# A change to a kernel

A Trainium2 kernel in raw Bass. Each change is traced through the code before it is run; then its result is given, and at the end why.

## The inputs

From the reference program:

~~~python
D_MODEL = 1024
BATCH = 1
SEQ = 512
DEPTH = 2
N_MIXERS = 2
N_LAYERS_A = (DEPTH + 1) // 2
N_LAYERS_B = DEPTH // 2
FOX_HEADS = 16
FOX_HEAD_DIM = D_MODEL // FOX_HEADS
Q_BLOCK = 128
FOX_IN = 4 * D_MODEL + FOX_HEADS
RET_HEADS = 4
RET_QK_DIM = D_MODEL // RET_HEADS
RET_V_DIM = 2 * D_MODEL // RET_HEADS
RET_CHUNK = 128
RET_IN = 2 * RET_HEADS * RET_QK_DIM + 2 * RET_HEADS * RET_V_DIM
N_GROUPS = 4
EXPERTS_PER_GROUP = 8
N_EXPERTS = N_GROUPS * EXPERTS_PER_GROUP
TOP_K = 2
EXPERT_FF = D_MODEL // 2
MOE_BLOCK = 128
EPS = 1e-6
NEG_INF = -1e30
ROPE_BASE = 10000.0
F32 = jnp.float32
GRID_W = 64
CTX_LEN = 256
ROPE_THETA = 10000.0
NORM_EPS = 1e-6
HEAD_DIM = 64
A_HEADS = 8
A_KV_HEADS = 2
A_WINDOW = 128
A_BLOCK = 128
B_HEADS = 8
B_Q_LORA = 384
B_KV_LORA = 256
B_NOPE = 64
B_ROPE = 32
B_V = 64
B_BLOCK = 128
C_HEADS = 16
C_KH = 8
C_KW = 16
A_WIDTH = A_HEADS * HEAD_DIM
A_KV_WIDTH = A_KV_HEADS * HEAD_DIM
B_WIDTH = B_HEADS * B_V
AB_MIX = A_WIDTH + B_WIDTH
def setup_inputs(seed=0):
    out = dict(first_inputs(seed))
    for name, value in second_inputs(seed + 1).items():
        if name != "x":
            out[name + "_2"] = value
    return out
def setup_inputs(seed=0):
    import zlib
    import numpy as np
    out = dict(_drawn_inputs(seed))
    spreads = {}
    factors = {'ret_gn_gain': 5.112,
     'norm_mix': 3.351,
     'router_group_b': 4.847,
     'router_expert_b': 5.041,
     'norm_final': 2.852,
     'ctx_2': 2.843,
     'ada_b_2': 7.329,
     'norm_g_2': 8.0,
     'a_sink_2': 8.0,
     'b_q_norm_g_2': 8.0,
     'b_w_uq_2': 4.763,
     'b_kv_norm_g_2': 8.0,
     'c_rpb_2': 7.887}
    for name, (base, spread) in spreads.items():
        noise = np.random.default_rng([zlib.crc32(name.encode()), seed]).standard_normal(out[name].shape)
        drawn = base * np.exp(spread * noise) if base else spread * noise
        out[name] = __import__('jax').numpy.asarray(drawn.astype(out[name].dtype))
    for name, factor in factors.items():
        out[name] = (out[name] * factor).astype(out[name].dtype)
    return out
~~~

## The kernel

This version passes the check below. Parts that the changes do not touch are left out, as marked.

~~~python
from contextlib import ExitStack
import numpy as np
import concourse.bass as bass
from concourse import mybir
F32 = mybir.dt.float32
U32 = mybir.dt.uint32
ALU = mybir.AluOpType
ACT = mybir.ActivationFunctionType
AXX = mybir.AxisListType.X
P = 128
D = 1024
KC = D // P
SEQ, CTX = 512, 256
NT, NCT = SEQ // P, CTX // P
# ... lines 15 to 93 left out
def build(nc, io):
    ctx = ExitStack()
    with ctx:
# ... lines 97 to 99 left out
        def sem(name):
            if name not in sems:
                sems[name] = ctx.enter_context(nc.semaphore(name))
            return sems[name]
        def dram(name, shape):
            return nc.dram_tensor(name, shape, F32, kind="Internal").ap()
        H = sb("H", [P, NT, D])
# ... lines 107 to 119 left out
        s2 = rt[:, 10, 0:64].rearrange("p (a b) -> p a b", a=4)
# ... lines 121 to 129 left out
        arena = sb("arena", [P, arena_f])
# ... lines 131 to 147 left out
        class Count:
            def __init__(self, name):
                self.sem, self.n = sem(name), 0
            def on(self, ins):
                self.n += 1
                ins.then_inc(self.sem, 1)
                return self.n
            def then(self, eng, ins):
                self.on(ins)
                eng.wait_ge(self.sem, self.n)
        dve_step = Count("dve_step")
        act_step = Count("act_step")
        w_ready = [sem(f"w_ready{i}") for i in range(RING)]
# ... lines 161 to 183 left out
        timeline = []
        done = {e: sem(f"done_{e}") for e in ("pe", "act", "dve", "pool")}
        class Stage:
            kind = None
            def __init__(self, tag):
# ... lines 189 to 191 left out
                timeline.append(self)
            def inline(self):
                timeline.remove(self)
                return self
            def s(self, name):
                return sem(f"{self.kind or self.tag}_{name}")
# ... lines 198 to 204 left out
            def pool(self, pool): pass
            def sp(self, sp): pass
        class Start(Stage):
# ... lines 208 to 222 left out
            def sp(self, sp):
                for t in range(NT):
                    sp.dma_start(H[:, t, :], io["x"][0, t * P:(t + 1) * P, :]).then_inc(self.s(f"rows{t}"), 16)
                    if t == 0:
                        sp.dma_start(cst[:, :], io["consts"]).then_inc(self.s("const"), 16)
        def clear_blocks(sp):
            sp.dma_start(HC[:, :, :], io["ctx_2"][0].rearrange("(t p) d -> p t d", p=P)).then_inc(sem("start_context"), 16)
            sp.wait_ge(sem("start_zero"), 1)
            for x, b0, b1 in ((xg_dram, SPARE // BR + NE, SPARE // BR + NE + EXTRA), (y_dram, 0, 2 * SEQ // BR + EXTRA)):
                x = x[b0 * BR:b1 * BR, :]
                n = x.shape[0] // P * P
                sp.dma_start(x[0:n].rearrange("(n p) d -> p n d", p=P),
                             Start.ZERO.unsqueeze(1).broadcast_to([P, n // P, D])).then_inc(sem("start_cleared"), 16)
                if n < x.shape[0]:
                    sp.dma_start(x[n:], Start.ZERO[0:x.shape[0] - n, :]).then_inc(sem("start_cleared"), 16)
        def blocks_cleared(eng):
            eng.wait_ge(sem("start_context"), 16)
            eng.wait_ge(sem("start_cleared"), 16 * 4)
# ... lines 241 to 314 left out
        class RawNorm(Stage):
# ... lines 316 to 324 left out
            def row(self, t):
                return H[:, t, :]
# ... lines 327 to 381 left out
            def act(self, act):
                even = range(0, NT, 2)
                for t in even:
                    i = act.activation(self.junks[0], H[:, t, :], ACT.Square, accum_out=st[:, 0, t:t + 1])
# ... lines 386 to 391 left out
            def dve(self, dve):
                for t in range(1, NT, 2):
                    dve_step.then(dve, dve.tensor_tensor_reduce(self.junks[1], H[:, t, :], H[:, t, :], 1.0, 0.0,
# ... lines 395 to 401 left out
        class FirstNorm(RawNorm):
            def act(self, act):
                for t in range(0, NT, 2):
                    act.wait_ge(sem(f"start_rows{t}"), 16)
                super().act(act)
            def dve(self, dve):
                for t in range(1, NT, 2):
                    dve.wait_ge(sem(f"start_rows{t}"), 16)
                dve.wait_ge(sem("start_const"), 16)
                super().dve(dve)
            def rows_there(self, pe, g):
                if g == 0:
                    pe.wait_ge(sem("start_const"), 16)
                for t in (2 * g, 2 * g + 1):
                    pe.wait_ge(sem(f"start_rows{t}"), 16)
        class Products(Stage):
# ... lines 418 to 423 left out
            def behind(self, norm):
                self.gate = norm.quarters()
                self.slack |= {(e, other): 1 for e in ("pe", "pool") for other in ("pe", "dve", "act")}
# ... lines 427 to 492 left out
            def pool(self, pool):
                self.drains(pool, "p")
# ... lines 495 to 665 left out
        class OutProj(Stage):
# ... lines 667 to 684 left out
            def row(self, t):
                return H[:, t, :] if t < NT else HC[:, t - NT, :]
# ... lines 687 to 729 left out
            def pool(self, pool):
                if self.layer is None:
                    return
                for n, (t, half) in enumerate(self.jobs()):
                    dst = self.row(t)[:, half * BANK:(half + 1) * BANK]
                    pool.wait_ge(self.s("added"), self.at("added") + n + 1)
                    pool.tensor_tensor(dst, self.tmp[:, n % 2, :], dst, ALU.add).then_inc(self.s("summed"), 1)
# ... lines 737 to 899 left out
        def seven_proj(tag, halves, w, layer):
# ... lines 901 to 920 left out
            for b in range(2):
# ... lines 922 to 932 left out
                def add(s, m, made, b=b):
                    dst = H[:, 2 * s:2 * s + 2, BANK * b + 256 * m:BANK * b + 256 * (m + 1)]
# ... lines 935 to 939 left out
        class LastProj(OutProj):
            Y, G, JUNK = region(4096, NT, D), region(8192, D), region(9216, D)
            def act(self, act):
                act.dma_start(self.G, io["final_g_2"].partition_broadcast(P)).then_inc(sem("last_gain"), 16)
                super().act(act)
                for t in range(NT):
                    act.wait_ge(self.s("summed"), self.at("summed") + 2 * t + 2)
                    if t:
                        act.wait_ge(sem("last_squared"), t)
                    act.activation(self.JUNK, H[:, t, :], ACT.Square, accum_out=st[:, 0, t:t + 1]).then_inc(sem("last_squared"), 1)
            def sp(self, sp):
                Weights.load(sp, self.unit)
                for t in range(NT):
                    sp.wait_ge(sem("last_made"), t + 1)
                    sp.dma_start(io["out"][0, t * P:(t + 1) * P, :], self.Y[:, t, :]).then_inc(sem("last_stored"), 16)
                sp.wait_ge(sem("last_stored"), 16 * NT)
            def made(self, dve, t):
                ms, tmp, y, r = (st[:, j, t:t + 1] for j in range(4))
                dve.wait_ge(sem("last_squared"), t + 1)
                dve_step.then(dve, dve.tensor_scalar(ms, ms, 1.0 / D, EPS, ALU.mult, ALU.add))
                root_of(dve, ms, y, tmp, r)
                dve.scalar_tensor_tensor(self.Y[:, t, :], H[:, t, :], r, self.G, ALU.mult, ALU.mult).then_inc(sem("last_made"), 1)
            def between(self, dve, n):
                if n == 0:
                    dve.wait_ge(sem("last_gain"), 16)
# ... lines 965 to 972 left out
        def route_weights(pool, layer):
            for dst, src in ((wr[:, :, 0:N_GROUPS], io["router_group_w"][layer].rearrange("(c p) g -> p c g", p=P)),
# ... lines 975 to 977 left out
                pool.dma_start(dst, src).then_inc(sem("route_loaded"), 16)
        class RouteProj(OutProj):
# ... lines 980 to 986 left out
            def r(self, name):
                return sem(f"route_{name}")
# ... lines 989 to 992 left out
            def pool(self, pool):
                pool.wait_ge(*self.n("loaded", 64))
                if self.l == 0:
                    blocks_cleared(pool)
                pool.wait_ge(*self.n("kept", 16 * 2))
                pool.wait_ge(*self.n("listed", 1))
                pool.memset(XT[:, :, :].rearrange("p c n -> p (c n)")[:, 0:2 * D], 0.0).then_inc(self.r("lists"), 1)
                pool.wait_ge(*self.n("lists", 2))
                self.experts.rows(pool, 1)
            def turn(self, pe, t):
# ... lines 1003 to 1005 left out
                for half in range(2):
                    for c in range(4):
                        i = pe.transpose(bank(self.free(half))[:, c * P:(c + 1) * P], H[:, t, (4 * half + c) * P:(4 * half + c + 1) * P], ident)
# ... lines 1009 to 1063 left out
            def first_rows(self, pe, t, c0, c1):
                pe.wait_ge(*self.n("first", t // 2 + 1))
                for c in range(c0, c1):
                    i = pe.matmul(psum[:, self.bank0 * BANK + c * P:self.bank0 * BANK + (c + 1) * P], H[:, t, c * P:(c + 1) * P],
# ... lines 1068 to 1078 left out
            def act(self, act):
                def square(t):
                    act.wait_ge(self.s("added"), self.at("added") + 2 * t + 2)
                    i = act.activation(self.rows[:, t, :], H[:, t, :], ACT.Square, accum_out=st[:, 0, t:t + 1])
# ... lines 1083 to 1089 left out
                def scale(g):
                    act.wait_ge(*self.n("rstd", g + 1))
                    act.wait_ge(*self.n("squared", 2 * g + 2))
                    for t in range(2 * g, 2 * g + 2):
                        act.activation(self.rows[:, t, :], H[:, t, :], ACT.Copy, scale=st[:, 3, t:t + 1]).then_inc(self.r("rowed"), 1)
# ... lines 1095 to 1203 left out
            def dve(self, dve):
                def step(i):
                    dve_step.then(dve, i)
                def add(n):
                    t, half = self.jobs()[n]
                    dst = H[:, t, half * BANK:(half + 1) * BANK]
# ... lines 1210 to 1308 left out
        class ContextWeights:
            units, value, per, freed = [], [], [0, 0], {}
            loaded = [sem("context_w0"), sem("context_w1")]
# ... lines 1312 to 1348 left out
        class ContextLane(Stage):
# ... lines 1350 to 1369 left out
            def norm_act(self, act, rows, junk):
                act_step.then(act, act.activation(junk, HC[:, 0, :], ACT.Square, accum_out=s2[:, 0, 0:1]))
                act.activation(junk, HC[:, 1, :], ACT.Square, accum_out=s2[:, 0, 1:2]).then_inc(self.norm.s("squares"), 1)
                act.wait_ge(*self.norm.till("rstd", 1))
                act.activation(rows[:, 0, :], HC[:, 0, :], ACT.Copy, scale=s2[:, 3, 0:1]).then_inc(self.norm.s("rows_a"), 1)
# ... lines 1375 to 1382 left out
            def norm_dve(self, dve, rows):
                ms, y, t, r = (s2[:, j, 0:2] for j in (0, 1, 2, 3))
# ... lines 1385 to 1388 left out
                dve.tensor_scalar(rows[:, 1, :], HC[:, 1, :], s2[:, 3, 1:2], None, ALU.mult).then_inc(self.norm.s("rows_v"), 1)
# ... lines 1390 to 1408 left out
        class ContextMixing(ContextLane):
# ... lines 1410 to 1492 left out
            def lora_act(self, act):
                self.latent.all_taken(act)
                for t in range(NCT):
                    act_step.then(act, act.activation(self.LJUNK, self.CQ[t], ACT.Square, accum_out=s2[:, 0, 4 + t:5 + t]))
                    i = act.activation(self.LJUNK[:, 0:KV_LORA], self.CKV[:, t, :], ACT.Square, accum_out=s2[:, 0, 6 + t:7 + t])
# ... lines 1498 to 1501 left out
                for t in range(NCT):
                    act.activation(self.CKV[:, t, :], self.CKV[:, t, :], ACT.Copy, scale=s2[:, 3, 6 + t:7 + t]).then_inc(self.lora.s("rows_a"), 1)
# ... lines 1504 to 1513 left out
            def lora_dve(self, dve):
                dve.wait_ge(*self.lora.till("squares", 1))
                for j, width in ((4, Q_LORA), (6, KV_LORA)):
                    ms = s2[:, 0, j:j + 2]
                    dve_step.then(dve, dve.tensor_scalar(ms, ms, 1.0 / width, EPS, ALU.mult, ALU.add))
                root_of(dve, *(s2[:, j, 4:8] for j in (0, 1, 2, 3)))
                dve.nop().then_inc(self.lora.s("rstd"), 1)
                for t in range(NCT):
                    dve.tensor_scalar(self.CQ[t], self.CQ[t], s2[:, 3, 4 + t:5 + t], None, ALU.mult).then_inc(self.lora.s("rows_v"), 1)
# ... lines 1523 to 1709 left out
            def stored(self, act):
                act.wait_ge(self.s("kept"), 16 * 7)
        class ContextValues(ContextLane):
# ... lines 1713 to 1762 left out
            def act(self, act, e, part):
# ... lines 1764 to 1774 left out
                if e == 16:
                    act.wait_ge(*self.norm.till("rows_a", 1))
                    act.dma_start(HC[:, 0, :], io["norm_final"].partition_broadcast(P)).then_inc(sem("second_gain"), 16)
# ... lines 1778 to 1799 left out
            def stored(self, act):
                act.wait_ge(self.s("kept"), 32)
        class Experts(Stage):
# ... lines 1803 to 1808 left out
            def __init__(self, tag, layer, after, route, lane):
                super().__init__(tag)
                self.lane = lane
# ... lines 1812 to 1834 left out
            def s(self, name):
                return sem(f"{self.tag if name[:2] == 'x_' else self.kind}_{name}")
# ... lines 1837 to 1855 left out
            def sp(self, sp):
# ... lines 1857 to 1872 left out
                for e in (NE - LATE - 2, NE - LATE - 1):
                    sp.wait_ge(*self.stored(e))
# ... lines 1875 to 1893 left out
            def result(self, pool, e):
                pool.wait_ge(self.s("y"), self.at("y") + e + 1)
                at = bass.IndirectOffsetOnAxis(ap=lists[:, e:e + 1], axis=0)
                pool.indirect_dma_start(self.y_halves, at, self.Y[e % 2], None, bounds_check=4 * SEQ - 1, oob_is_err=False)\
                    .then_inc(self.s(f"stored{e % 2}"), 16)
            def stored(self, e):
                name = f"stored{e % 2}"
                return self.s(name), self.at(name) + 16 * (e // 2 + 1)
# ... lines 1902 to 1930 left out
            def pe(self, pe):
# ... lines 1932 to 1943 left out
                for e in range(NE):
# ... lines 1945 to 1957 left out
                    self.lane.pe(pe, e, 0)
                    pe.wait_ge(self.s("h"), self.at("h") + e + 1)
                    self.turn_h(pe).then_inc(self.s("h_turned"), 1)
                    self.lane.pe(pe, e, 1)
# ... lines 1962 to 2007 left out
            def collect_early(self, dve):
                for t in range(NT):
                    dve.wait_ge(self.s(f"got{t}"), self.at(f"got{t}") + 16)
                    for k in range(2):
                        i = dve.scalar_tensor_tensor(H[:, t, :], self.YG[:, t, k, :], self.route.EARLY_GATES[:, k, t:t + 1], H[:, t, :],
# ... lines 2013 to 2015 left out
            def late_sum(self, dve, t):
                dve.wait_ge(self.s("late_weighed"), self.at("late_weighed") + t + 1)
                dve.tensor_tensor(H[:, t, :], psum[:, self.SUMS[t] * BANK:(self.SUMS[t] + 2) * BANK], H[:, t, :], ALU.add)\
# ... lines 2019 to 2034 left out
            def dve(self, dve):
                for e in range(NE):
# ... lines 2037 to 2042 left out
                    self.lane.dve(dve, e, 0)
# ... lines 2044 to 2047 left out
                    self.lane.dve(dve, e, 1)
# ... lines 2049 to 2065 left out
            def act(self, act):
                def result(e):
                    act.wait_ge(self.s("downed"), self.at("downed") + e + 1)
                    if e >= 2:
                        act.wait_ge(*self.stored(e - 2))
                    act.activation(self.Y[e % 2], bank(5), ACT.Copy).then_inc(self.s("y"), 1)
                for e in range(NE):
# ... lines 2073 to 2076 left out
                    self.lane.act(act, e, 0)
                    self.lane.act(act, e, 1)
# ... lines 2079 to 2082 left out
                for half in range(2):
                    act.wait_ge(*self.stored(NE - LATE - 2 + half))
                    act.activation(self.Y[half], bank(self.LATE_BANKS[half]), ACT.Copy).then_inc(self.s("y"), 1)
                self.lane.finished(act)
# ... lines 2087 to 2100 left out
            def pool(self, pool):
                self.lane.first_weights(pool)
                for e in range(NE):
                    if e % 2 and e // 2 + 2 < NE // 2:
                        pool.wait_ge(self.s("turned"), self.at("turned") + e // 2 + 1)
                        self.rows(pool, e // 2 + 2)
                    if 0 < e <= NE - LATE:
                        self.result(pool, e - 1)
                    self.lane.next_weights(pool, e)
                self.lane.weights_used(pool)
                n = pool.value_load(ovn[0:1, 0:1], min_val=0, max_val=EXTRA)
                with pool.If(n > 0):
                    pool.dma_start(self.route.rows, x_dram.rearrange("(p t) d -> p t d", t=NT)).then_inc(self.s("x_scattered"), 16)
                    pool.wait_ge(self.s("x_scattered"), 16)
                    for t in range(NT):
                        for k in range(2):
                            pool.indirect_dma_start(xg_dram, bass.IndirectOffsetOnAxis(ap=top8i[:, 1, t, k:k + 1], axis=0),
                                                    self.route.rows[:, t, :], None).then_inc(self.s("x_scattered"), 16)
                    pool.wait_ge(self.s("x_scattered"), 16 * (2 * NT + 1))
                    pool.wait_ge(self.s("x_done"), 1)
                    pool.wait_ge(*self.summed(NT))
                    for n, (t, k) in enumerate((t, k) for t in range(NT) for k in range(2)):
                        late = bass.IndirectOffsetOnAxis(ap=didx[:, k, t:t + 1], axis=0)
                        row = self.route.rows[:, n % 4, :]
                        pool.indirect_dma_start(row, None, y_dram, late, bounds_check=2 * SEQ + EXTRA * BR - 1, oob_is_err=False)\
                            .then_inc(self.s("x_scattered"), 16)
                        pool.wait_ge(self.s("x_scattered"), 16 * (2 * NT + 1 + n + 1))
                        pool.tensor_scalar(row, row, self.route.OVER_GATES[:, k, t:t + 1], None, ALU.mult).then_inc(self.s("x_done"), 1)
                        pool.wait_ge(self.s("x_done"), 2 * n + 2)
                        pool.tensor_tensor(H[:, t, :], row, H[:, t, :], ALU.add).then_inc(self.s("x_done"), 1)
                        pool.wait_ge(self.s("x_done"), 2 * n + 3)
        class CombineNorm(RawNorm):
            JUNK = region(3 * NT * D, D)
            def __init__(self, tag, experts):
                super().__init__(tag, gain_cols(V_MIX + KC), diag=2 * NT * D)
                self.experts, self.lane = experts, experts.lane
                self.slack = {(e, other): 1 for e in ("pe", "dve", "act") for other in ("pe", "dve", "act")}
            def totals(self):
                return dict(super().totals(), squares=NT)
            def rows_there(self, pe, g):
                pe.wait_ge(*self.experts.summed(2 * g + 2))
            def act(self, act):
                for t in range(NT):
                    act.wait_ge(*self.experts.summed(t + 1))
                    if t:
                        act.wait_ge(self.s("squares"), self.at("squares") + t)
                    act.activation(self.JUNK, H[:, t, :], ACT.Square, accum_out=st[:, 0, t:t + 1]).then_inc(self.s("squares"), 1)
                self.take_turned(act)
                self.lane.stored(act)
            def dve(self, dve):
                ms, t_, y, r = (st[:, j, 0:NT] for j in range(4))
                dve.wait_ge(self.s("squares"), self.at("squares") + NT)
                dve_step.then(dve, dve.tensor_scalar(ms, ms, 1.0 / D, EPS, ALU.mult, ALU.add))
                root_of(dve, ms, y, t_, r)
                self.diagonals(dve, r)
                self.scale_columns(dve)
        class CombineNorms(RawNorm):
            Z = region(2 * NT * D, NT, D)
            G, JUNK = HC[:, 0, :], region(13312, D)
            one, two = slice(0, NT), slice(NT, 2 * NT)
            def __init__(self, tag, experts):
                super().__init__(tag, lambda c: amod[:, 0, c, 0:1], lambda c: modc[:, 0, c, 0:1], diag=NT * D)
                self.experts, self.lane = experts, experts.lane
                self.slack = {(e, other): 1 for e in ("pe", "dve", "act") for other in ("pe", "dve", "act")}
            def totals(self):
                return dict(super().totals(), squares=2 * NT, rows_v=NT)
            def row(self, t):
                return self.Z[:, t, :]
            def rows_there(self, pe, g):
                pe.wait_ge(self.s("rows_v"), self.at("rows_v") + 2 * g + 2)
            def act(self, act):
                for k in range(2):
                    for t in range(NT):
                        n = NT * k + t
                        act.wait_ge(*((self.s("rows_v"), self.at("rows_v") + t + 1) if k else self.experts.summed(t + 1)))
                        if n:
                            act.wait_ge(self.s("squares"), self.at("squares") + n)
                        act.activation(self.JUNK, (self.Z if k else H)[:, t, :], ACT.Square, accum_out=s2[:, 0, n:n + 1])\
                            .then_inc(self.s("squares"), 1)
                self.take_turned(act)
                self.add_shift(act)
                self.lane.stored(act)
            def dve(self, dve):
                dve.wait_ge(sem("second_gain"), 16)
                for t in range(NT):
                    dve.wait_ge(*self.experts.summed(t + 1))
                    dve.tensor_tensor(self.Z[:, t, :], H[:, t, :], self.G, ALU.mult).then_inc(self.s("rows_v"), 1)
                dve.wait_ge(self.s("squares"), self.at("squares") + 2 * NT)
                ms, both = s2[:, 0, self.one], s2[:, 0, self.two]
                dve_step.then(dve, dve.tensor_scalar(ms, ms, 1.0 / D, EPS, ALU.mult, ALU.add))
                dve_step.then(dve, dve.tensor_scalar(s2[:, 1, self.two], ms, EPS, None, ALU.mult))
                dve_step.then(dve, dve.scalar_tensor_tensor(both, both, 1.0 / D, s2[:, 1, self.two], ALU.mult, ALU.add))
                root_of(dve, both, s2[:, 2, self.two], s2[:, 1, self.two], s2[:, 3, self.one])
                self.diagonals(dve, s2[:, 3, self.one])
# ... lines 2195 to 2202 stand in the diff
        class FoxProducts(Products):
            def __init__(self, tag, half, z, c, nc_, tmp, QT, KT):
                super().__init__(tag)
                self.half, self.z, self.c, self.nc_, self.tmp, self.QT, self.KT = half, z, c, nc_, tmp, QT, KT
                self.us, self.lead = (), 0
            def ds(self, name):
                return sem(f"decay_{name}")
            def sp(self, sp):
                for u in self.us:
                    Weights.load(sp, u)
                if not self.half:
                    clear_blocks(sp)
            def pool(self, pool):
                self.pool_sums(pool)
                pool.memset(self.QT[64:66, :, :], 1.0).then_inc(self.ds("ones"), 1)
                pool.memset(self.KT[64:66, :, :], 1.0).then_inc(self.ds("ones"), 1)
                pool.wait_ge(self.ds("ones"), 2 * self.half + 2)
                if not self.half:
                    pool.wait_ge(self.ds("cum"), 1)
                for h in range(8):
                    g = 8 * self.half + h
                    pool.dma_start(self.QT[64:65, h, :], self.c[g:g + 1, :]).then_inc(self.ds("laid"), 16)
                    pool.dma_start(self.KT[65:66, h, :], self.nc_[g:g + 1, :]).then_inc(self.ds("laid"), 16)
                if self.half:
                    route_weights(pool, 0)
                pool.wait_ge(self.ds("laid"), 16 * 16 * (self.half + 1))
            def dve(self, dve):
                if not self.half:
                    self.drains(dve, "v", 0, self.lead)
                    z, c, tmp = self.z[0:FOX_H], self.c[0:FOX_H], self.tmp[0:FOX_H]
                    self.taken(dve, self.jobs[self.lead - 1])
                    dve.scalar_tensor_tensor(tmp, z, -1.0, z, ALU.mult, ALU.max).then_inc(self.ds("abs"), 1)
                    dve.wait_ge(self.ds("log"), 2)
                    dve_step.then(dve, dve.scalar_tensor_tensor(tmp, z, 0.0, tmp, ALU.min, ALU.subtract))
                    dve_step.then(dve, dve.memset(z, 1.0))
                    dve_step.then(dve, dve.tensor_tensor_scan(c, z, tmp, 0.0, ALU.mult, ALU.add))
                    dve.tensor_scalar(self.nc_[0:FOX_H], c, -1.0, None, ALU.mult).then_inc(self.ds("cum"), 1)
                self.drains(dve, "v", self.lead)
            def act(self, act):
                if not self.half:
                    tmp = self.tmp[0:FOX_H]
                    self.drains(act, "a", 0, self.lead)
                    act.wait_ge(self.ds("abs"), 1)
                    act.activation(tmp, tmp, ACT.Exp, scale=-1.0).then_inc(self.ds("log"), 1)
                    act.wait_ge(self.ds("log"), 1)
                    act.activation(tmp, tmp, ACT.Ln, bias=1.0).then_inc(self.ds("log"), 1)
                self.drains(act, "a", self.lead)
        def use_units(stage, *us):
            def sp(eng):
                for u in us:
                    Weights.load(eng, u)
            stage.sp = sp
        def loads(stage, *pairs):
            def pool(eng):
                for dst, src in pairs:
                    eng.dma_start(dst, src).then_inc(stage.s("small"), 16)
                stage.pool_sums(eng)
                eng.wait_ge(stage.s("small"), stage.at("small") + 16 * len(pairs))
            stage.pool = pool
# ... lines 2262 to 2272 stand in the diff
        def gain_cols(at):
            return lambda c: cols[:, at + c:at + c + 1]
        M_ROWS = XT[:, 0, SEQ:SEQ + 2 * P].rearrange("p (a b) -> p a b", a=2)
        def modulation(p, unit, layer, q):
            x = M_ROWS[:, q % 2, :]
            def fill(pe, ps):
                w = Weights.view(unit, 0, KC, 512)
                for c in range(KC):
                    for g in range(4):
                        i = pe.matmul(ps[0][32 * g:32 * g + 32, 0:P], cmod[:, c, :], w[:, c, g * P:(g + 1) * P],
                                      start=(c == 0), stop=(c == KC - 1))
                return i
            rows = p.job("v", fill, lambda dve, ps: dve.tensor_copy(x, ps[0][:, 0:P]), units=(unit,), release=(1,))
            def take(dve, ps):
                b = adab[:, 24 * layer + 4 * q:24 * layer + 4 * q + 4].unsqueeze(2).broadcast_to([P, 4, 2])
                both = ps[0][:, 0:P].rearrange("p (g r) -> p g r", g=4)[:, :, 0:2]
                m = dve.tensor_tensor(modc[:, layer, 4 * q:4 * q + 4, :], both, b, ALU.add)
                if q != 3:
                    return m
                dve_step.then(dve, m)
                g = cols[:, V_NG + KC * layer:V_NG + KC * (layer + 1)].unsqueeze(2).broadcast_to([P, KC, 2])
                return dve.scalar_tensor_tensor(amod[:, layer], modc[:, layer, 8:16, :], 1.0, g, ALU.add, ALU.mult)
            return lambda: p.job("v", turn([x]), take, after=[rows])
        def fox():
            QT, KT = region(12288, 8, SEQ), region(16384, 8, SEQ)
            V, GT = region(20480, NT, 512), region(22528, 4, SEQ)
            c, nc_, z, tmp = (region(24576 + 512 * i, SEQ) for i in range(4))
            bf = rt[:, 11, 16:17]
            norm = FirstNorm("n0", gain_cols(V_MIX))
            norm.slack = {(e, other): 1 for e in ("pe", "act", "dve", "pool") for other in done}
            w = io["fox_w_in"][0]
            def small(pool):
                pool.dma_start(wr[:, :, 0:FOX_H], w[:, 4 * D:4 * D + FOX_H].rearrange("(c p) g -> p c g", p=P)).then_inc(sem("forget_w"), 16)
                pool.dma_start(bf[0:FOX_H], io["fox_b_f"][0].unsqueeze(1)).then_inc(sem("forget_w"), 16)
                pool.wait_ge(sem("forget_w"), 32)
            norm.pool = small
            quads = [region(1024 * a, 4, 256) for a in range(6)]
            sevens = Sevens(quads[0:4], quads[4], quads[5])
            for g in range(2):
                p = FoxProducts(f"fox{g}", g, z, c, nc_, tmp, QT, KT)
                us, ms = [], []
                for i in range(4):
                    us.append(Weights.add((0, KC, 512, w[:, D * i + 512 * g:D * i + 512 * (g + 1)])))
                    if i < 3:
                        ms.append(Weights.add((0, KC, 512, io["ada_w_2"][0][:, 512 * (3 * g + i):512 * (3 * g + i + 1)])))
                p.us = [u for pair in zip(us, ms) for u in pair] + us[3:]
                if not g:
                    p.behind(norm)
                sevens.begin(p).weight_sums(us[0], tokens=True, eng="v" if g else "p")
                def forget(p=p):
                    def fill(pe, ps):
                        pe.wait_ge(*p.gate[3])
                        for k in range(KC):
                            i = pe.matmul(ps[0][0:FOX_H, :], wr[:, k, 0:FOX_H], XT[:, k, 0:SEQ], start=(k == 0), stop=(k == KC - 1))
                        return i
                    p.job("v", fill, lambda eng, ps: eng.tensor_scalar(z[0:FOX_H], ps[0][0:FOX_H, :], bf[0:FOX_H], None, ALU.add))
                    p.lead = len(p.jobs)
                for i, (dst, scale) in enumerate(((QT, DH ** -0.5), (KT, None))):
                    def out(s, m, dst=dst):
                        return [(dst[0:64, 4 * m + hh:4 * m + hh + 3:2, 256 * s:256 * (s + 1)], lambda x, hh=hh: x[64 * hh:64 * (hh + 1)])
                                for hh in range(2)]
                    sevens.unit(us[i], False, out, scale=scale, then=lambda u=us[i + 1]: sevens.weight_sums(u), lead=(i == 0),
                                early=forget if i == g == 0 else None)
                    if i:
                        turned()
                    turned = modulation(p, ms[i], 0, 3 * g + i)
# ... lines 2339 to 2351 left out
        def place(tag):
            return next(k for k, stage in enumerate(timeline) if stage.tag == tag)
# ... lines 2354 to 2358 left out
        def moe(layer, after):
            route = next(stage for stage in timeline if stage.tag == ("fo1", "ro3")[layer])
            lane = ContextValues("late", 1) if layer else ContextMixing("early", 0)
            experts = Experts(f"ex{layer}", layer, after, route, lane.inline())
# ... lines 2363 to 2425 left out
            def pool(self, pool):
                for i in range(NT):
                    pool.wait_ge(self.s("normed"), self.at("normed") + i + 1)
                    pool.tensor_tensor(R_Y[:, i, :], R_Y[:, i, :], R_G[:, i, :], ALU.mult).then_inc(self.s("gated"), 1)
# ... lines 2430 to 2436 left out
        def retention():
# ... lines 2438 to 2459 left out
            for h in range(RET_H):
# ... lines 2461 to 2470 left out
                if h == 0:
                    loads(p, (R_ROT, io["rot"]), (R_DEC, io["decay"]))
                    sevens.split += (qk[0],)
                    p.behind(next(x for x in timeline if x.tag == "cb0"))
                    sevens.begin(p).weight_sums(qk[0], tokens=True, eng="p")
                    queries_keys(p, qk[0], (p.s("small"), p.at("small") + 32), lambda: sevens.weight_sums(uv), True)
                else:
                    sevens.begin(p).weight_sums(uv)
                if last:
                    p.pool = lambda pool: route_weights(pool, 1)
                if modulated:
                    turned = modulation(p, m0, 1, 0)
                sevens.unit(uv, True, whole(R_V), then=lambda: sevens.weight_sums(ug), lead=(h > 0))
                if modulated:
                    turned()
                    turned = modulation(p, m1, 1, 1)
                sevens.unit(ug, True, whole(R_G), func=ACT.Silu)
                if modulated:
                    turned()
                    modulation(p, m2, 1, 2)()
                inner = Products(f"rq{h}", width=4).inline()
                if not last:
                    qk = qk_unit(h + 1)
                    use_units(inner, qk)
                    sevens.split += (qk,)
                    sevens.begin(inner).weight_sums(qk)
                    lead = len(inner.jobs)
                    queries_keys(inner, qk)
                    first = sevens.middle
                else:
                    lead = 0
                    ms = [modulation_unit(3 + i) for i in range(3)]
                    use_units(inner, *ms)
                    turned = None
                    for i, m in enumerate(ms):
                        then = modulation(inner, m, 1, 3 + i)
                        if turned:
                            turned()
                        turned = then
                    turned()
                    first = len(inner.jobs)
                r = Retain(f"rn{h}", h, inner, lead, first)
                u = Weights.add((0, 4, D, io["ret_w_out"][0][512 * h:512 * (h + 1), :]))
                where = dict(bank0=4, ready=r.laid())
                o = RouteProj("ro3", 1, u, 4, R_YT, **where) if last else OutProj(f"ro{h}", u, 4, R_YT, NT, **where)
                o.slack = {("pe", "dve"): 1}
                use_units(o, u)
        def mod_norms(layer):
            RawNorm(f"m{layer}", lambda c: amod[:, layer, c, 0:1], lambda c: modc[:, layer, c, 0:1], diag=18432)
        def tok_T(p, us, at, k, n, cs, x, dst, take_of, eng, ctx_too=True, release=False):
            p.job(eng, mm_T(us, at, k, n, cs, x, 0, SEQ), take_of(dst[:, 0:SEQ]), units=(us,),
                  release=(1,) if release and not ctx_too else ())
            if ctx_too:
                p.job(eng, mm_T(us, at, k, n, cs, x, SEQ, CTX), take_of(dst[:, SEQ:SEQ + CTX]), units=(us,),
                      release=(1,) if release else ())
        ZT_A, ZT_B = region(9216, 4, SEQ), region(24000, 4, SEQ)
        def mixer_a():
            QT, KT = region(12288, 8, SEQ), region(18432, 2, SEQ)
            V, ZT = region(19968, NTA, P), ZT_A
            QR, KR, TMP = region(0, NT, 512), region(2048, NT, P), region(2560, 4, 256)
            QSUM = region(17408, 2, 256)
            w = io["ab_in_w_2"][0]
            sevens = Sevens([region(3584 + 1024 * a, 4, 256) for a in range(4)], region(20736, 4, 256), region(21760, 4, 256))
            p = FetchingProducts("pa")
            p.pairs = *((KT[DH:P, g, 0:CTX], context_k_a[g * DH:(g + 1) * DH, :]) for g in range(2)), (V[:, NT:NTA, :], context_v_a)
            uq = Weights.add((0, KC, 512, w[:, 0:512]))
            uk = Weights.add((0, KC, 256, w[:, 512:768]))
# ... lines 2538 to 2544 stand in the diff
                    pend.pop(0)()
            def turn_pairs(dve, s, m, sums, plus):
                if plus is not None:
                    dve_step.then(dve, dve.tensor_tensor(QSUM, sums, plus, ALU.add))
                    sums = QSUM
                pairs = lambda x: x.rearrange("p t (h i two) -> p t h i two", h=4, two=2)
                tab = lambda at: cst[:, at + 64 * s:at + 64 * (s + 1)].rearrange("p (t i) -> p t i", t=2).unsqueeze(2).broadcast_to([P, 2, 4, 32])
                tmp = [TMP[:, j, :].rearrange("p (t h i) -> p t h i", t=2, h=4) for j in range(4)]
                x, dst = pairs(sums), pairs(QR[:, 2 * s:2 * s + 2, 256 * m:256 * (m + 1)])
                dve.tensor_tensor(tmp[0], x[:, :, :, :, 0], tab(C_COSA), ALU.mult)
                dve.tensor_tensor(tmp[1], x[:, :, :, :, 1], tab(C_SINA), ALU.mult)
                dve.tensor_tensor(tmp[2], x[:, :, :, :, 0], tab(C_SINA), ALU.mult)
                dve_step.then(dve, dve.tensor_tensor(tmp[3], x[:, :, :, :, 1], tab(C_COSA), ALU.mult))
                dve.tensor_tensor(dst[:, :, :, :, 0], tmp[0], tmp[1], ALU.subtract)
                return dve.tensor_tensor(dst[:, :, :, :, 1], tmp[2], tmp[3], ALU.add)
            quarters = {}
            sevens.begin(p).weight_sums(uq, tokens=True, eng="p")
            sevens.unit(uq, True, hook=turn_pairs, post=lambda s, m, job: quarters.update({(s, m): job}),
                        then=lambda: sevens.weight_sums(uz), lead=True)
            for t in range(NT):
                def later(t=t):
                    def take(eng, ps):
                        for half in range(2):
                            for hh in range(2):
                                src = ps[0][hh * DH:(hh + 1) * DH, :].rearrange("p (c t) -> p c t", c=4)
                                i = eng.activation(QT[half * DH:(half + 1) * DH, hh:8:2, t * P:(t + 1) * P],
                                                   src, ACT.Copy, scale=DH ** -0.5)
                        return i
                    return p.job("a", turn([QR[:, t, c * P:(c + 1) * P] for c in range(4)]), take,
                                 after=[quarters[t // 2, 0], quarters[t // 2, 1]])
                pend.append(later)
            for t in range(NT):
                cos = cst[:, C_COSA + 32 * t:C_COSA + 32 * (t + 1)]
                sin = cst[:, C_SINA + 32 * t:C_SINA + 32 * (t + 1)]
                kr = KR[:, t, :]
                def take(dve, ps, t=t, kr=kr, cos=cos, sin=sin):
                    dve.tensor_copy(V[:, t, :], ps[0][:, P:2 * P])
                    return rope_rows(kr.rearrange("p (h i two) -> p h i two", h=2, two=2),
                                     lambda ps: ps[0][:, 0:P].rearrange("p (h i two) -> p h i two", h=2, two=2),
                                     cos, sin, 2, 32, [TMP[:, j, 0:64].rearrange("p (h i) -> p h i", h=2) for j in range(4)])(dve, ps)
                made = p.job("v", mm_R(uk, 0, KC, 256, 0, 256, XT, t), take, units=(uk,), release=(1,) if t == NT - 1 else (), scratch=True)
                def later(t=t, kr=kr, made=made):
                    def take(act, ps):
                        for g in range(2):
                            i = act.activation(KT[0:DH, g, t * P:(t + 1) * P], ps[0][g * DH:(g + 1) * DH, 0:P], ACT.Copy)
                        return i
                    return p.job("a", turn([kr]), take, after=[made])
                pend.append(later)
                flush(NT)
            def rows_scaled(eng):
                eng.wait_ge(*p.till("fetched", 16 * len(p.pairs)))
            sevens.unit(uz, False, turned_whole(ZT), func=ACT.Silu, when=rows_scaled)
            flush(0)
            near = lambda i: [k for k in (i + 1, i - 1) if 0 <= k < NT]
            edge = lambda i: 384 - len(near(i)) * P
            def scores(h, i):
                q, g = QT[:, h, i * P:(i + 1) * P], h // 4
                k = lambda j: KT[0:DH, g, j * P:(j + 1) * P]
                return [(512, 768, q[DH:P], KT[DH:P, g, 0:CTX]),
                        *((edge(i) + j * P, edge(i) + (j + 1) * P, q[0:DH], k(n)) for j, n in enumerate([*near(i), i]))]
            def masks(i):
                at = C_CAUSAL if i < NT - 1 else C_ANTI
                return edge(i), cst[:, at:at + 384 - edge(i)]
            Sinks("aa", 8, NT, lambda i: (edge(i), 769), scores, lambda i: [*near(i), i, NT, NT + 1],
                  lambda h, kt: V[:, kt, (h // 4) * DH:(h // 4 + 1) * DH], lambda q: ZT[:, q, 0:SEQ], add=masks)
        class LoraNorms(Stage):
# ... lines 2611 to 2621 left out
            def act(self, act):
                for i, (k, t) in enumerate(self.items):
                    rows, dst, at, width = self.sides[k]
                    self.p.taken(act, self.p.latents[k][t])
                    ins = act.activation(self.JUNK[:, 0:width], rows[:, t, :], ACT.Square, accum_out=s2[:, 0, i:i + 1])
# ... lines 2627 to 2636 left out
            def dve(self, dve):
                for k in range(2):
                    rows, dst, at, width = self.sides[k]
                    w = slice(NT * k, NT * (k + 1))
                    ms, y0, y, r = (s2[:, j, w] for j in range(4))
# ... lines 2642 to 2644 left out
                    for t in range(NT):
                        dve.tensor_scalar(rows[:, t, :], rows[:, t, :], s2[:, 3, NT * k + t:NT * k + t + 1], None, ALU.mult)\
# ... lines 2647 to 2661 left out
        class LoraProducts(Products):
            norms, latents, rest = None, None, 0
            def pe(self, pe):
                super().pe(pe)
                self.norms.pe(pe)
            def act(self, act):
                self.drains(act, "a", 0, self.rest)
                self.norms.act(act)
                self.drains(act, "a", self.rest)
                self.norms.out_act(act)
            def dve(self, dve):
                self.drains(dve, "v", 0, self.rest)
                self.norms.dve(dve)
                self.drains(dve, "v", self.rest)
                self.norms.out_dve(dve)
        def mixer_b():
# ... lines 2678 to 2710 left out
            p.norms = LoraNorms("bn", p, ((CQ, cqT, V_BQ, Q_LORA), (CKV, ckvT, V_BKV, KV_LORA))).inline()
# ... lines 2712 to 2776 left out
            def pool(self, pool):
                for pair in range(1, self.heads // 2 - 1):
                    pool.wait_ge(self.s("max"), self.at("max") + 2 * NT * pair)
                    for h in range(2 * pair + 2, 2 * pair + 4):
                        self.load(pool, h)
                    self.band(pool, range(2 * pair + 2, 2 * pair + 4))
# ... lines 2783 to 2790 left out
            def pool(self, pool):
                for h in range(4):
                    self.neighbours.load(pool, h)
                super().pool(pool)
                self.neighbours.band(pool, range(4))
        def mixer_c():
            w = io["c_in_w_2"][0]
            sevens = Sevens([region(18432 + 1024 * a, 4, 256) for a in range(4)], region(0, 4, 256), region(1024, 4, 256))
            for g in range(2):
# ... lines 2800 to 2822 left out
                if not g:
                    p.behind(next(x for x in timeline if x.tag == "m1"))
# ... lines 2825 to 2848 left out
        n_stage = len(timeline)
        def run(eng, what):
            for k, stage in enumerate(timeline):
# ... lines 2852 to 2858 left out
        def _(sp):
            for stage in timeline:
# ... lines 2861 to 2887 left out
~~~

## The check

Each version is built for the chip and then run in the instruction-level simulator with its race detector on. The run must end, and the outputs must be finite and agree with the reference within bounds. A version can fail by a data race, a semaphore race, a deadlock, NaN or inf, wrong values, a read of memory that it has not written, or a refusal by the build. The simulator fills memory that was never written with NaN and refuses most reads of bytes that still belong to an earlier tile.

## Change 1, to the kernel above

~~~diff
--- before.py
+++ after.py
@@ -2195,8 +2195,7 @@
                 root_of(dve, ms, s2[:, 2, self.one], s2[:, 3, self.two], s2[:, 1, self.one])
                 dve.nop().then_inc(sem("first_root"), 1)
                 self.scale_columns(dve)
-            def pool(self, pool):
-                self.lane.stored(pool)
+            def scale_rows(self, pool):
                 pool.wait_ge(sem("first_root"), 1)
                 for t in range(NT):
                     pool.tensor_scalar(H[:, t, :], self.Z[:, t, :], s2[:, 1, t:t + 1], None, ALU.mult)
@@ -2262,11 +2261,16 @@
             stage.small = 16 * len(pairs)
         class FetchingProducts(Products):
             pairs = ()
+            norms = None
             def pool(self, pool):
+                if self.norms:
+                    self.norms.lane.stored(pool)
                 self.pool_sums(pool)
                 pool.wait_ge(done["act"], place(self.tag))
                 for dst, src in self.pairs:
                     pool.dma_start(dst, src).then_inc(self.s("fetched"), 16)
+                if self.norms:
+                    self.norms.scale_rows(pool)
                 pool.wait_ge(*self.till("fetched", 16 * len(self.pairs)))
             def totals(self):
                 return dict(super().totals(), fetched=16 * len(self.pairs))
@@ -2538,7 +2542,8 @@
             uz = Weights.add((0, KC, 512, w[:, 768:1280]))
             use_units(p, uq, uk, uz)
             p.slack = {(e, "pool"): 1 for e in ("pe", "act", "dve")}
-            p.behind(next(x for x in timeline if x.tag == "cb1"))
+            p.norms = next(x for x in timeline if x.tag == "cb1")
+            p.behind(p.norms)
             pend = []
             def flush(n):
                 while len(pend) > n:
~~~

### Trace

1. The hunks in order.
   - Hunk 1: `CombineNorms.pool` becomes `scale_rows`. It drops `self.lane.stored(pool)` and keeps the wait on `first_root` and four `pool.tensor_scalar` from Z and `s2[:, 1, t]` into H.
   - Hunk 2: `FetchingProducts.pool` calls `lane.stored` first, then `pool_sums`, the wait on `done["act"]`, the DMAs that increment `fetched`, then `scale_rows`, then the wait on `fetched`.
   - Hunk 3: stage "pa" gets `p.norms`, the "cb1" stage. `behind` receives the same object as before.

2. Hunk 1, operands. `pool.tensor_scalar(H[:, t, :], self.Z[:, t, :], s2[:, 1, t:t + 1], ...)` is unchanged: SBUF only, which GpSimd may touch. `s2[:, 1, one]` is the result of the second `root_of`. It precedes `dve.nop().then_inc(sem("first_root"), 1)`, and `pool.wait_ge(sem("first_root"), 1)` still stands before the reads. The producer side of the moved reads is unchanged.

3. Hunk 2, can Pool hang? `lane.stored` waits for `kept` at 32, from the expert stage's lane. `done["act"]` at `place("pa")` needs Act through cb1. Act in cb1 needs Z from DVE and the H sums, neither of which waits for cb1's Pool body on a printed line. `first_root` comes from DVE in cb1. No cycle shows.

4. Hunk 2, H. Could Pool overwrite H while cb1 still reads it? Act squares H for `n` 0 to 3, and DVE multiplies H into Z. `wait_ge(self.s("squares"), ... + 2 * NT)` puts all eight squares before the roots, hence before `first_root`. DVE's own reads are complete too, since `rows_v` feeds the later squares. This closes.

5. Hunk 2, Z, the source that must stay intact until Pool has read it. `Z = region(2 * NT * D, NT, D)` starts at 8192, four rows of 1024:
   - t=0: 8192–9216
   - t=1: 9216–10240
   - t=2: 10240–11264
   - t=3: 11264–12288

   The writers in "pa" are QR 0–2048, KR 2048–2560, TMP 2560–3584, quads 3584–7680, QT from 12288, QSUM 17408, KT 18432, V 19968, and the last two quads from 20736. All miss Z. `ZT = ZT_A = region(9216, 4, SEQ)` is 9216–11264, exactly Z rows 1 and 2.

6. What orders the ZT write after Pool's read of Z? ZT is written by `sevens.unit(uz, False, turned_whole(ZT), func=ACT.Silu, when=rows_scaled)`, and `rows_scaled` is `eng.wait_ge(*p.till("fetched", 16 * len(p.pairs)))`. There are three pairs: two KT halves and V, so the target is 48 above the stage base.
   - Before: Pool ran the four scalings in cb1, then issued the three DMAs in pa, so `fetched` could grow only once Pool had gone past the scalings.
   - After: the loop issues all three DMAs first, then calls `scale_rows`. `fetched` reaches 48 from the DMAs alone, with Pool possibly before t=0.

   The wait now says nothing about the scaling.

7. Could another wait cover it? `p.slack = {(e, "pool"): 1 for e in ("pe", "act", "dve")}` lets Act enter pa without the preceding stage's Pool count. In any case the scaling is now in pa's own Pool body, whose completion cannot be counted until the body ends. `pool_sums` comes before `scale_rows`, so a dependency on weight sums does not cover it. The four tensor operations increment nothing. Pool's last wait on `fetched` orders Pool behind the DMAs, not Act behind Pool. The Trainium architecture page of the Trainium skill states that engines run in parallel and are ordered only by semaphores. The Silu write and the Pool reads of rows 1 and 2 are left unordered. Act reaches uz after the query work, so the bytes may happen to be right in time; that is not an ordering.

8. A second place: `pool_sums` formerly followed Pool's wait on `first_root`. The quads at 3584–4608 cover cb1's diagonals offset 4096 (`diag=NT * D`). Whether `pool_sums` writes there, and behind which gate, is in left-out lines, so no finding rests on it.

9. Hunk 3: only the stage whose `norms` is set runs the moved code, and it runs once. The `s2` and H users after pa can be covered by pa's Pool completion; the stage waits are left out.

10. Weighing: the forecast is a race between Pool's read of Z rows 1–2 and Act's write of ZT at 9216–11264. `fetched` had carried that order and no longer does. The detector should report it before any value is compared. Wrong values would need Pool to be late by the whole query phase, which is less likely.

Verdict before the run: it fails with a data race (chance of passing: 5 in 100).

### Result

The version failed with a data race.

~~~text
RaceCondition: Single-core race (core 0)
WRITE(arena) without proper synchronization with prior op READ(arena) which is Pool instruction #200, but this WRITE is only synchronized with Pool instructions through #194.
Prior Instruction I-23142 :  PL TensorScalarPtr out=[dt.float32@H_set+1024:[[4096, 128], [1, 1024]]] in=[dt.float32@arena_set+9216:[[26624, 128], [1, 1024]], dt.float32@rt_set+1297:[[1536, 128], [1, 1]]] op0=AluOpType.mult reverse0=False op1=AluOpType.bypass reverse1=False apply_transpose=False is_tensor_scalar_addr=False is_scalar_tensor_tensor=False is_tensor_tensor_scan=False negate_second_output=False 
Current Instruction I-15454 : ACT Activation wait:S[products_fetched]>=48 out=[dt.float32@arena_set+9216:[[26624, 128], [512, 2], [1, 256]]] in=[dt.float32@psum_set+2560:[[4096, 128], [1, 512]], 0, 1, 0] func=ActivationFunctionType.Silu  update:S[products_taken_a]++1
~~~

## Trying a fix

Step 6 found it: Act's Silu at `arena` 9216 waits only for `products_fetched` >= 48, reaching Pool #194, while Pool #200 reads that Z row. Act needs a count from the scalings. `first_root` can carry it: Pool adds four after its wait, so Act waits for `1 + NT`.

~~~diff
--- before.py
+++ after.py
@@ -2199,5 +2199,5 @@
                 pool.wait_ge(sem("first_root"), 1)
                 for t in range(NT):
-                    pool.tensor_scalar(H[:, t, :], self.Z[:, t, :], s2[:, 1, t:t + 1], None, ALU.mult)
+                    pool.tensor_scalar(H[:, t, :], self.Z[:, t, :], s2[:, 1, t:t + 1], None, ALU.mult).then_inc(sem("first_root"), 1)
         class FoxProducts(Products):
             def __init__(self, tag, half, z, c, nc_, tmp, QT, KT):
@@ -2599,4 +2599,5 @@
             def rows_scaled(eng):
                 eng.wait_ge(*p.till("fetched", 16 * len(p.pairs)))
+                eng.wait_ge(sem("first_root"), 1 + NT)
             sevens.unit(uz, False, turned_whole(ZT), func=ACT.Silu, when=rows_scaled)
             flush(0)
~~~

Five on `first_root` needs the increment from DVE and all four from Pool, so every Z read precedes the Silu write. Pool's increments follow its own wait for 1, so that wait stays sound. Keeping the `fetched` wait preserves the order of the copies. No cycle appears, since the scalings need nothing from Act's Silu. The remaining risks are a left-out user of `first_root` and a later reuse of `s2` or H that relied on Pool finishing in cb1. Chance of passing: 88 in 100.

The patched version passed the check.

The run confirms that a count of the scalings at Act's wait closes the race; the patched version was not run on a chip. The patch cures the fault and keeps the fetches ahead of the scalings. Its wait is wider than the bytes need: the first ZT write waits for all four rows, though ZT covers rows 1 and 2. Whether the kept `fetched` wait is still needed was not tested alone.

## Why change 1 failed

The rule that decides is the one step 7 takes from the Trainium architecture page: engines run in parallel, and only semaphores order them. A count covers the work that increments it and whatever that work was ordered after, not work that the engine issues later; after the change the scalings come after the fetches that `fetched` counts.

Before the change the scalings stood in cb1's Pool body, ahead of the fetches in pa. That their completion was counted between the two stages is likely, but those stage lines are left out.

A chip would have the same unordered overwrite of Z, so it could scale wrong data; not run.

The trace in hindsight. Step 6 decided it: "The wait now says nothing about the scaling." Step 5's overlap of ZT with rows 1 and 2 holds.

Step 3 (what `done["act"]` covers) and step 7 (when a stage's Pool completion is counted) rested on left-out stage lines. Step 6's earlier order, "only once Pool had gone past the scalings", also leaned on them, since issue alone is not completion.

The result settles step 7's doubt: Act had no other wait that reached the read. Step 8's doubt over `pool_sums` stays unshown by the failing run; the patched version keeps that placement and passes the simulator.

To carry over. When work moves to a later place on one engine, list every wait elsewhere that relied on its old position. Check that each such wait is still ordered after the completion of the moved reads and writes, through their own increments or those of work ordered after them, before another engine uses their bytes.
